# A change to a kernel

A Trainium2 kernel in raw Bass for eight cores. Each change is traced through the code before it is run; then its result is given, and at the end why.

## The inputs

From the reference program:

~~~python
D_MODEL = 1024
BATCH = 1
SEQ = 512
DEPTH = 2
DEC_BATCH = 8
DEC_SEQ = 4
PAST_LEN = 4096
PAGE_SIZE = 128
N_EVEN = (DEPTH + 1) // 2
N_ODD = DEPTH // 2
D_A = D_MODEL // 2
CONV_W = 31
D_B = D_MODEL // 2
POOL_WINDOWS = (2, 4, 8, 16)
N_POOL_GROUPS = len(POOL_WINDOWS)
POOL_G = D_B // N_POOL_GROUPS
MAX_WIN = max(POOL_WINDOWS)
D_C = D_MODEL
H_C = 8
DH_C = D_C // H_C
CHUNK = 128
D_FF = 4 * D_MODEL
N_MOD = 6
EPS = 1e-6
kernel_name = "hybrid_conv_pool_gmlp_decoder_step"
_drawn_inputs = setup_inputs
def setup_inputs(seed: int = 0) -> dict:
    key = jax.random.key(seed)
    ks = iter(jax.random.split(key, 40))
    f32 = jnp.float32
    nrm = lambda shape, s: jax.random.normal(next(ks), shape, f32) * s
    gain = lambda shape: 1.0 + nrm(shape, 0.1)
    return {
        "x_prompt": nrm((BATCH, SEQ, D_MODEL), 1.0),
        "x_sample": nrm((DEC_BATCH, DEC_SEQ, D_MODEL), 1.0),
        "c_prompt": nrm((BATCH, D_MODEL), 1.0),
        "c_sample": nrm((DEC_BATCH, D_MODEL), 1.0),
        "state_conv": nrm((N_EVEN, DEC_BATCH, CONV_W - 1, D_A), 0.5),
        "state_pool": nrm((N_EVEN, DEC_BATCH, MAX_WIN - 1, D_B), 1.0),
        "w_ada": nrm((DEPTH, D_MODEL, N_MOD * D_MODEL), 0.5 * D_MODEL ** -0.5),
        "b_ada": nrm((DEPTH, N_MOD * D_MODEL), 0.1),
        "g_mix": gain((DEPTH, D_MODEL)),
        "g_ffn": gain((DEPTH, D_MODEL)),
        "w_in_ab": nrm((N_EVEN, D_MODEL, 2 * D_A + D_B), D_MODEL ** -0.5),
        "w_dw": nrm((N_EVEN, CONV_W, D_A), CONV_W ** -0.5),
        "b_dw": nrm((N_EVEN, D_A), 0.02),
        "g_conv_ln": gain((N_EVEN, D_A)),
        "b_conv_ln": nrm((N_EVEN, D_A), 0.02),
        "w_pool": nrm((N_EVEN, N_POOL_GROUPS, POOL_G, POOL_G), POOL_G ** -0.5),
        "s_pool": gain((N_EVEN, D_B)),
        "w_out_ab": nrm((N_EVEN, D_A + D_B, D_MODEL), (D_A + D_B) ** -0.5),
        "w_in_c": nrm((N_ODD, D_MODEL, 2 * D_C), D_MODEL ** -0.5),
        "g_v_ln": gain((N_ODD, D_C)),
        "b_v_ln": nrm((N_ODD, D_C), 0.02),
        "w_spatial": nrm((N_ODD, H_C, CHUNK, CHUNK), CHUNK ** -0.5),
        "b_spatial": gain((N_ODD, H_C, CHUNK)),
        "w_out_c": nrm((N_ODD, D_C, D_MODEL), D_C ** -0.5),
        "w_ffn1": nrm((DEPTH, D_MODEL, D_FF), D_MODEL ** -0.5),
        "w_ffn2": nrm((DEPTH, D_FF, D_MODEL), D_FF ** -0.5),
        "g_final": gain((D_MODEL,)),
    }
def setup_inputs(seed=0):
    import zlib
    import numpy as np
    out = dict(_drawn_inputs(seed))
    spreads = {}
    factors = {'b_dw': 8.0, 'g_conv_ln': 3.177, 'b_conv_ln': 23.103, 'b_v_ln': 2.96, 's_pool': 2.822}
    for name, (base, spread) in spreads.items():
        noise = np.random.default_rng([zlib.crc32(name.encode()), seed]).standard_normal(out[name].shape)
        drawn = base * np.exp(spread * noise) if base else spread * noise
        out[name] = __import__('jax').numpy.asarray(drawn.astype(out[name].dtype))
    for name, factor in factors.items():
        out[name] = (out[name] * factor).astype(out[name].dtype)
    return out
~~~

## The kernel

This version passes the check below. Parts that the changes do not touch are left out, as marked.

~~~python
from contextlib import ExitStack
import numpy as np
import concourse.bass as bass
from concourse import mybir
ALU = mybir.AluOpType
ACT = mybir.ActivationFunctionType
F32 = mybir.dt.float32
F32R = mybir.dt.float32r
CORES = 8
P = 128
D = 1024
KT = D // P
SEQ, BATCH_S, SEQ_S = 512, 8, 4
PROMPT_CORES = SEQ // P
ROLES = (0, 4, 1, 5, 2, 6, 3, 7)
CORE_OF = [ROLES.index(role) for role in range(CORES)]
SEQS = BATCH_S // (CORES - PROMPT_CORES)
DA = D // 2
AT = DA // P
TAPS = 31
HIST = TAPS - 1
PHIST = 15
WINDOWS = (2, 4, 8, 16)
REACH = max(WINDOWS)
LATE = 3
FF = 4 * D
QUARTERS = FF // D
HEADS = 8
EPS = 1e-6
NMOD = 6
SH1, SC1, GT1, SH2, SC2, GT2 = range(NMOD)
KINDS = {SH1: 0, SC1: 1, SH2: 2, SC2: 3}
HALO = 32
SPLIT = 32
CONDS = 32
SECOND = SEQ_S + HIST
USED = SECOND + SEQ_S
LOADED, TAIL = 48, 32
GROUPS = 4
GW = D // GROUPS
BANK = 512
BLOCK = 2 * D
PITCH = BLOCK + 64
ROWS = 2 * P
RING = 11
AHEAD = 3
HALVES = 4
DVE_TILES = AT - 2
POOL_TILE, ACT_TILE = AT - 2, AT - 1
POOL_DIAGS, ACT_DIAGS = 2 * D // P, 8
CONV_STEPS = DVE_TILES * TAPS + 1
OUT_AB_ORDER = (2, 3, 0, 1)
V_GMIX, V_GFFN = 0, 2 * KT
V_BADA = 4 * KT
V_BDW = V_BADA + 2 * len(KINDS) * KT
V_WDW = V_BDW + AT
V_GCLN = V_WDW + TAPS * AT
V_BCLN, V_SPOOL = V_GCLN + AT, V_GCLN + 2 * AT
V_ALL = V_SPOOL + AT
E_C, E_VEC = 0, 2 * KT
E_IDENT = E_VEC + V_ALL
E_ALL = E_IDENT + P
C_SEL = 0
C_BAND = P
C_BAND_HALO = C_BAND + AT * P
C_MASK, C_MASK_HALO = C_BAND_HALO + AT * REACH, C_BAND_HALO + AT * REACH + 1
C_BS = C_MASK_HALO + 1
C_HIST = C_BS + HEADS
C_ALL = C_HIST + 2 * P
N_X, N_HALO, N_CONV, N_FFN0, N_ODD, N_V, N_FFN1, N_FINAL = range(8)
class Own:
    def __init__(self, eng, sem):
        self.eng, self.sem, self.n = eng, sem, 0
    def step(self, instruction):
        instruction.then_inc(self.sem, 1)
        self.n += 1
    def after(self):
        self.eng.wait_ge(self.sem, self.n)
def transposed_behind(order):
    return {order.index(("ffn2", layer, q, 0)) - 2: q for layer in (order[0][1],) for q in range(QUARTERS)}
def ffn_order(layer):
    steps = [("ffn1", 0), ("ffn1", 1), ("ffn2", 0), ("ffn1", 2), ("ffn2", 1), ("ffn1", 3), ("ffn2", 2), ("ffn2", 3)]
    return [(name, layer, q, c) for name, q in steps for c in range(4)]
def stream_order():
    def ada(layer, *kinds):
        return [("ada", layer, i, c) for i in kinds for c in range(4)]
    def four(name):
        return [(name, c) for c in range(4)]
    gate0, gate1, shift1, ffn0 = ada(0, GT1), ada(1, GT1), ada(1, SH1), ffn_order(0)
    late = [("late", c) for c in range(LATE)]
    out_ab = [("out_ab", c) for c in OUT_AB_ORDER]
    return [*ada(0, SC1, SH1), *four("in_ab"), ("in_pool", 0), ("in_pool", 1), *ada(0, SH2, SC2), *gate0[:1],
            *out_ab[:2], *gate0[1:], *out_ab[2:], *ada(0, GT2), *shift1[:2], *ffn0[:2], *shift1[2:], *ffn0[2:],
            *ada(1, SC1), *gate1[:2], *four("in_v")[:2], *gate1[2:], *four("in_v")[2:], *four("in_u"), *ada(1, SH2),
            *four("out_c"), *ada(1, SC2), *ada(1, GT2)[:1], *ffn_order(1), *late]
ORDER = stream_order()
BLOCK_OF = {name: n for n, name in enumerate(ORDER)}
SPLITS = [n for n, name in enumerate(ORDER) if name[0] not in ("ada", "late")]
SPLIT_OF = {ORDER[n]: s for s, n in enumerate(SPLITS)}
BY_BANK = (("out_ab", OUT_AB_ORDER[-1]), ("out_c", 3), *[("ffn2", layer, QUARTERS - 1, 3) for layer in range(2)])
# ... lines 101 to 109 left out
    def ffn(layer):
        f, t = (lambda q: (("f", layer, q), f"F{q % 2}")), (lambda q: [(("ft", layer, q, b), f"T{b}") for b in range(2)])
        return [f(0), f(1), *t(0), (("ffn", layer), "Y"), f(2), *t(1), f(3), *t(2), *t(3)]
# ... lines 113 to 126 left out
USE_OF = psum_uses()
# ... lines 128 to 145 left out
def full_counts():
    count, of = {}, {}
    for name, (region, _) in USE_OF.items():
        if last_block(name) is None:
            count[region] = count.get(region, 0) + 1
            of[name] = count[region]
    return of
FULL_OF = full_counts()
PIECES = [(N_X, 0), (N_X, 1), ("mix", "pooled"), ("mix", "convolved"), (N_FFN0, 0), (N_FFN0, 1),
          *[("ft", 0, q, b) for q in range(QUARTERS) for b in range(2)], (N_ODD, 0), (N_ODD, 1), ("yt", 0), ("yt", 1),
          (N_FFN1, 0), (N_FFN1, 1), *[("ft", 1, q, b) for q in range(QUARTERS) for b in range(2)]]
PIECE_OF = {name: n for n, name in enumerate(PIECES)}
MADE_OF = {name: n for n, name in enumerate([name for name in PIECES if name[0] == "mix" or
                                             name[0] in (N_FFN0, N_ODD, N_FFN1) and name[1] == 0 or name[0] == N_X])}
ADDED_OF = {n: i for i, n in enumerate((N_FFN0, N_ODD, N_FFN1, N_FINAL))}
STD_OF = {n: i for i, n in enumerate((N_X, N_HALO, N_CONV, N_V))}
MODULATED_OF = {n: i for i, n in enumerate((N_X, N_FFN0, N_ODD, N_FFN1))}
FIRST, SECOND_BANK = slice(0, BANK), slice(BANK, D)
GATED = ("out_ab", ("ffn", 0), "out_c", ("ffn", 1))
XN_OF = {n: i for i, n in enumerate((N_X, N_HALO, N_CONV, N_FFN0, N_ODD, N_FFN1))}
def decoder_step(nc, I, O):
    ctx = ExitStack()
    with ctx:
        def sb(name, shape, dt=F32, where=ctx):
            return where.enter_context(nc.sbuf_tensor(name, shape, dt))
        def sem(name):
            return ctx.enter_context(nc.semaphore(name))
# ... lines 173 to 181 left out
        gate_rows = sb("gate_rows", [P, 2, GW])
        gate_bias = sb("gate_bias", [P, 4, GW])
        broad = sb("broad", [P, 3, D])
        ws_t = sb("ws_t", [P, HEADS, P])
        w_pool = sb("w_pool", [P, AT, P])
        early = sb("early", [P, E_ALL])
        slot = sb("slot", [P, C_ALL])
        cT = sb("cT", [P, KT, CONDS])
        c_sig = sb("c_sig", [P, KT, 2])
        mod_t = sb("mod_t", [P, KT, CONDS])
        mod = sb("mod", [P, 2, len(KINDS), KT, 2])
# ... lines 193 to 198 left out
            hist = sb("hist", [P, D], where=zone)
# ... lines 200 to 211 left out
        rows = broad[0:1, :, :]
        conv_n = acc.rearrange("p j c -> p (j c)")
        pool_diag = gates.rearrange("p g (n c) -> p (g n) c", c=P)
        affine, affine_sig = sig.rearrange("p (j t) -> p j t", j=AT), d
        c_rows = early[:, E_C:E_C + 2 * KT].rearrange("p (k v) -> p k v", v=2)
        vec, ident = early[:, E_VEC:E_VEC + V_ALL], early[:, E_IDENT:E_IDENT + P]
        hist_halo = slot[:, C_HIST:C_HIST + 2 * P].rearrange("p (v n) -> p v n", v=2)
        g_v, b_v, g_final = [broad[:, i, :] for i in range(3)]
        psum = ctx.enter_context(nc.psum_tensor("psum", [P, 8, BANK], F32))
        region = {"F0": psum[:, 0:2, :], "F1": psum[:, 2:4, :], "T0": psum[:, 4:5, :], "T1": psum[:, 5:6, :],
                  "Y": psum[:, 6:8, :]}
        late_gates = psum[:, 2:6, :]
# ... lines 224 to 228 left out
        early_loaded, x_loaded, halo_loaded = sem("early_loaded"), sem("x_loaded"), sem("halo_loaded")
        slot_loaded = sem("slot_loaded")
        rows_loaded, hist_loaded, bias_loaded = sem("rows_loaded"), sem("hist_loaded"), sem("bias_loaded")
        pool_w_loaded, ws_loaded = sem("pool_w_loaded"), sem("ws_loaded")
        const_ready, zeroed, ws_masked = sem("const_ready"), sem("zeroed"), sem("ws_masked")
        dve_step, act_step = sem("dve_step"), sem("act_step")
        c_sigmoid, c_silu = sem("c_sigmoid"), sem("c_silu")
        var_ready, std_ready, xn_ready = sem("var_ready"), sem("std_ready"), sem("xn_ready")
        gate_rows_ready, gate_half = sem("gate_rows_ready"), sem("gate_half")
# ... lines 238 to 251 left out
        def at(name):
            return region[USE_OF[name][0]]
        def full(eng, name):
            n = last_block(name)
            if n is None:
                eng.wait_ge(psum_full[USE_OF[name][0]], FULL_OF[name])
            else:
                eng.wait_ge(block_used, n + 1)
        def raw_landed(eng, n):
            eng.wait_ge(raw_full[n % RING], 16 * (n // RING + 1))
        def parts_ready(eng, s, half):
            eng.wait_ge(lo_ready, 2 * s + half + 1)
        def freed(name):
            return psum_free[USE_OF[name][0]]
        def wide(ap):
            return ap.rearrange("p b n -> p (b n)")
        block = ctx.enter_context(nc.Block())
        @block.sync
        def _(sp):
            def slot_free(n):
                before = n - RING
                if before < 0:
                    return
                if ORDER[before] in SPLIT_OF and ORDER[before][0] not in ("in_ab", "in_pool"):
                    parts_ready(sp, SPLIT_OF[ORDER[before]], 1)
                else:
                    sp.wait_ge(block_used, before + 1)
            def stream(lo, hi):
                for n in range(lo, hi):
                    slot_free(n)
                    sp.dma_start(raw[:, n % RING, :], I["stream"][n, :, 0:BLOCK]).then_inc(raw_full[n % RING], 16)
            sp.dma_start(early[:, :], I["early"]).then_inc(early_loaded, 16)
            stream(0, 1)
            sp.dma_start(x[:, :], I["x"]).then_inc(x_loaded, 16)
            stream(1, 2)
            sp.dma_start(x_halo[:, :], I["x_halo"]).then_inc(halo_loaded, 16)
            stream(2, RING)
            sp.dma_start(slot[:, :], I["slot"]).then_inc(slot_loaded, 16)
            sp.wait_ge(zeroed, 2)
            sp.dma_start(hist[0:LOADED, :], I["hist"]).then_inc(hist_loaded, 16)
            stream(RING, RING + 3)
            for g in range(GROUPS):
                sp.dma_start(gate_bias[32 * g:32 * g + 2, :, :], I["gate_bias"][g]).then_inc(bias_loaded, 16)
            sp.dma_start(w_pool[:, :, :], I["w_pool"]).then_inc(pool_w_loaded, 16)
            sp.dma_start(rows[:, :, :], I["rows"]).then_inc(rows_loaded, 16)
            stream(RING + 3, 2 * RING)
            sp.dma_start(ws_t[:, :, :], I["ws_t"]).then_inc(ws_loaded, 16)
            stream(2 * RING, len(ORDER) - 1)
            n = len(ORDER) - 1
            slot_free(n)
            for half, landed in enumerate((raw_full[n % RING], late_second)):
                cols = slice(half * D, (half + 1) * D)
                sp.dma_start(raw[:, n % RING, cols], I["stream"][n, :, cols]).then_inc(landed, 16)
            sp.wait_ge(out_ready[0], 1)
            sp.dma_start(O["y"][:, FIRST], xn[:, FIRST]).then_inc(y_stored, 16)
            sp.wait_ge(y_stored, 16 * 2)
            sp.wait_ge(state_stored, 16 * 3)
            sp.wait_ge(v_stored, 16)
        @block.gpsimd
        def _(pool):
            g = nc.gpsimd
            g.memset(cT[:, :, :], 0.0).then_inc(const_ready, 1)
            g.memset(eps[:, :], EPS).then_inc(const_ready, 1)
            g.memset(ones[:, :], 1.0).then_inc(const_ready, 1)
            g.memset(hist[:, :], 0.0).then_inc(zeroed, 1)
            g.memset(gate_bias[:, :, :], 0.0).then_inc(zeroed, 1)
            pool.wait_ge(early_loaded, 16)
            for tap in range(TAPS):
                if tap >= POOL_DIAGS:
                    pool.wait_ge(pool_diag_used, tap - POOL_DIAGS + 1)
                w = V_WDW + tap * AT + POOL_TILE
                g.tensor_scalar(pool_diag[:, tap % POOL_DIAGS, :], ident, vec[:, w:w + 1], None, ALU.mult)\
                    .then_inc(pool_diag_ready, 1)
            pool.wait_ge(tok_ready, 4)
            g.dma_start(O["state"][0:LOADED, :], hist[0:LOADED, :]).then_inc(state_stored, 16)
            g.dma_start(O["state"][LOADED:LOADED + TAIL, :], hist[P - TAIL:P, :]).then_inc(state_stored, 16)
            g.dma_start(O["state_halo"], hist_halo[:, :, :]).then_inc(state_stored, 16)
            pool.wait_ge(ws_loaded, 16)
            g.affine_select(out=ws_t[:, :, :], in_=ws_t[:, :, :], compare_op=ALU.is_ge, fill=0.0, base=0,
                            pattern=[[0, HEADS], [1, P]], channel_multiplier=-1).then_inc(ws_masked, 1)
            pool.wait_ge(v_ready, 1)
            g.dma_start(O["v"], v[0:LOADED, :]).then_inc(v_stored, 16)
        @block.tensor
        def _(pe):
            def take(name):
                r_name, n = USE_OF[name]
                if n:
                    pe.wait_ge(psum_free[r_name], n)
                return region[r_name]
            def give(name, mm):
                mm.then_inc(psum_full[USE_OF[name][0]], 1)
            def piece_ready(name):
                pe.wait_ge(piece_lo, PIECE_OF[name] + 1)
            def transposes(name, src, rows_in):
                out = take(name)
                for i, ap in enumerate(src):
                    mm = nc.tensor.transpose(out[0:ap.shape[1], 0, i * rows_in:(i + 1) * rows_in], ap,
                                             ident[0:rows_in, 0:rows_in])
                give(name, mm)
            def norm_transposes(norm, src):
                pe.wait_ge(xn_ready, XN_OF[norm] + 1)
                for b in range(2):
                    transposes(("xt", norm, b), [src[:, k * P:(k + 1) * P] for k in range(4 * b, 4 * b + 4)], P)
            def broadcast(name, i):
                out = take(name)
                for b in range(2):
                    mm = nc.tensor.matmul(out[:, b, :], ones[:, :], rows[:, i, b * BANK:(b + 1) * BANK], start=True, stop=True)
                give(name, mm)
            def ada(layer, i, lo=0, hi=4):
                out = take(("ada", layer, i)) if lo == 0 else at(("ada", layer, i))
                for c in range(lo, hi):
                    n = BLOCK_OF[("ada", layer, i, c)]
                    raw_landed(pe, n)
                    for kk in range(2):
                        k = 2 * c + kk
                        for grp in range(GROUPS):
                            src = kk * D + grp * GW
                            mm = nc.tensor.matmul(out[32 * grp:32 * grp + 32, 0, 0:GW], cT[:, k, :],
                                                  raw[:, n % RING, src:src + GW], start=(k == 0), stop=(k == KT - 1 or (layer, i, k) == (1, GT2, 1)),
                                                  skip_group_check=True)
                    mm.then_inc(block_used, 1)
            def gate(layer, i, n):
                out = take(("gate", layer, i))
                pe.wait_ge(gate_rows_ready, n + 1)
                for grp in (0, 2, 1, 3):
                    if grp == 1:
                        pe.wait_ge(gate_half, n + 1)
                    part = slice(32 * grp, 32 * grp + 32)
                    mm = nc.tensor.matmul(out[:, grp // 2, grp % 2 * GW:(grp % 2 + 1) * GW], slot[part, C_SEL:C_SEL + P],
                                          gate_rows[part, n % 2, :], start=True, stop=True, skip_group_check=True)
                    if grp == 2:
                        mm.then_inc(gate_half, 1)
                give(("gate", layer, i), mm)
            def late_ada():
                out = take("late")
                for name in ("late_gate", "late_gate_2", "late_gate_3"):
                    take(name)
                def rows(n, k, half, src, width, first=False):
                    for grp in range(GROUPS):
                        at_ = src + grp * width
                        mm = nc.tensor.matmul(out[32 * grp:32 * grp + 32, half, 0:P], cT[:, k, :],
                                              raw[:, n % RING, at_:at_ + P], start=first, stop=(k == KT - 1),
                                              skip_group_check=True)
                    return mm
                def spread(half):
                    pe.wait_ge(late_rows, half + 1)
                    for grp in range(GROUPS):
                        part = slice(32 * grp, 32 * grp + 32)
                        mm = nc.tensor.matmul(late_gates[:, grp, half * P:(half + 1) * P], slot[part, C_SEL:C_SEL + P],
                                              gate_rows[part, 1, half * P:(half + 1) * P], start=True, stop=True,
                                              skip_group_check=True)
                    mm.then_inc(late_gate, 1)
# ... lines 404 to 441 left out
            def halo_product(name, out, k0, parts, first, last):
                n = BLOCK_OF[name]
                w = raw[:, n % RING, :].rearrange("p (k v g n) -> p k g v n", v=parts, g=GROUPS, n=P)
                kts = w.shape[1]
                for kk in range(kts):
                    for grp in range(GROUPS):
                        mm = nc.tensor.matmul(out[32 * grp:32 * grp + 32, 0:parts * P], h_halo[:, k0 + kk, :], w[:, kk, grp],
                                              start=(first and kk == 0), stop=(last and kk == kts - 1), skip_group_check=True)
                mm.then_inc(block_used, 1)
            def projection(name, act, behind=None):
                out = take(name)
                for c in range(4):
                    if behind and c == 2:
                        behind()
                    product((name, c), out, 2 * c, act, c == 0, c == 3)
# ... lines 457 to 481 left out
                            transposes(("ft", layer, q, b), parts, P)
            pe.wait_ge(c_silu, 1)
            ada(0, SC1)
            pe.wait_ge(early_loaded, 16)
            norm_transposes(N_X, xn)
            ada(0, SH1, 0, 2)
            pe.wait_ge(xn_ready, XN_OF[N_HALO] + 1)
# ... lines 489 to 508 left out
            def convolve(lo, hi):
                for tap in range(lo, hi):
                    first = HALO - HIST + tap
                    for bank, tile, matrix, n, ready, used in (
                            (0, POOL_TILE, pool_diag, POOL_DIAGS, pool_diag_ready, pool_diag_used),
                            (1, ACT_TILE, diag, ACT_DIAGS, diag_ready, diag_used)):
                        pe.wait_ge(ready, tap + 1)
                        mm = nc.tensor.matmul(conv[:, bank, 0:P], matrix[:, tap % n, :], a_ext[:, tile, first:first + P],
                                              start=(tap == 0), stop=(tap == TAPS - 1), skip_group_check=True)
                        if tap < TAPS - 1:
                            mm.then_inc(used, 1)
                        elif bank:
                            give("conv_pe", mm)
            pe.wait_ge(a_ready, 2)
            convolve(0, 4)
            out = take("pool_d")
            pe.wait_ge(tok_ready, 4)
            for i in range(AT):
                cols = slice(DA + i * P, DA + (i + 1) * P)
                nc.tensor.matmul(out[:, 0, i * P:(i + 1) * P], hist[:, cols], slot[:, C_BAND + i * P:C_BAND + (i + 1) * P],
                                 start=True, stop=False, skip_group_check=True)
                mm = nc.tensor.matmul(out[:, 0, i * P:i * P + REACH], hist_halo[:, 1, :],
                                      slot[:, C_BAND_HALO + i * REACH:C_BAND_HALO + (i + 1) * REACH], start=False, stop=True,
# ... lines 532 to 551 left out
                    mm = nc.tensor.transpose(out_n[:, bank, j * P:(j + 1) * P], conv_n[:, j * P:(j + 1) * P], ident)
            give("conv_n", mm)
            ada(0, GT1, 0, 1)
            piece_ready(("mix", "pooled"))
            out = take("out_ab")
            def mixer_product(i):
                c = OUT_AB_ORDER[i]
                product(("out_ab", c), out, 2 * c, (h_hi, h_lo), i == 0, i == 3)
# ... lines 560 to 581 left out
            projection("in_v", (h_hi, h_lo), lambda: ada(1, GT1, 2, 4))
            projection("in_u", (h_hi, h_lo))
            out = take("spatial")
            pe.wait_ge(ws_masked, 1)
            pe.wait_ge(v_ready, 1)
            for i in range(HEADS):
                mm = nc.tensor.matmul(out[:, i // 4, i % 4 * P:(i % 4 + 1) * P], ws_t[:, i, :], v[:, i * P:(i + 1) * P],
                                      start=True, stop=True, skip_group_check=True)
            give("spatial", mm)
            gate(1, GT1, 2)
# ... lines 592 to 604 left out
        def _(act):
            own = Own(act, act_step)
            sc = nc.scalar
            def half_hi(name, half):
                n, s = BLOCK_OF[name], SPLIT_OF[name]
                if s >= 2 and half == 0:
                    act.wait_ge(half_used, s - 1)
                elif s >= 2:
                    act.wait_ge(block_used, SPLITS[s - 2] + 1)
                raw_landed(act, n)
                sc.activation(w_hi[:, (2 * s + half) % HALVES, :], raw[:, n % RING, half * D:(half + 1) * D], ACT.Copy)\
                  .then_inc(hi_ready, 1)
            def weights_hi(name):
                for half in range(2):
                    half_hi(name, half)
            def four_hi(name, lo=0, hi=4):
                for c in range(lo, hi):
                    weights_hi((name, c))
            def table_of(function):
                own.step(sc.activation(stat[:, N_X, 19:20], eps[:, :], function))
                own.after()
            def std(norm):
                rows_in = HALO if norm == N_HALO else P
                act.wait_ge(var_ready, STD_OF[norm] + 1)
                sc.activation(stat[0:rows_in, norm, 15:16], stat[0:rows_in, norm, 14:15], ACT.Sqrt,
                              bias=eps[0:rows_in, :]).then_inc(std_ready, 1)
            def added_std(n, norm):
                act.wait_ge(x_added, 2 * n + 2)
                own.step(sc.activation(xn[:, :], x[:, :], ACT.Square, accum_out=stat[:, norm, 14:15]))
                own.after()
                sc.activation(stat[:, norm, 15:16], stat[:, norm, 14:15], ACT.Sqrt, scale=1.0 / D, bias=eps[:, :])\
                    .then_inc(added_ready, 1)
            def made_hi(dst, src, name):
                if name in MADE_OF:
                    act.wait_ge(piece_made, MADE_OF[name] + 1)
                sc.activation(dst, src, ACT.Copy).then_inc(piece_hi, 1)
            def norm_pieces_hi(layer, norm, sh, sc_):
                act.wait_ge(mod_ready, MODULATED_OF[norm] + 1)
# ... lines 643 to 651 left out
                for b in range(2):
                    made_hi(h_hi[:, 4 * b:4 * b + 4, :], h[:, 4 * b:4 * b + 4, :], (norm, b))
            def psum_pieces_hi(dst, names):
                for b, name in enumerate(names):
                    full(act, name)
                    sc.activation(dst[:, 4 * b:4 * b + 4, :].rearrange("p k t -> p (k t)"), at(name)[:, 0, :], ACT.Copy)\
                      .then_inc(piece_hi, 1)
            def copy_out(dst, name, signal=None):
                full(act, name)
                sc.activation(dst, wide(at(name)), ACT.Copy).then_inc(freed(name), 1)
            def ffn_hi(layer, lo, hi):
                for name in ffn_order(layer)[lo:hi]:
                    weights_hi(name)
            def diagonals(lo, hi):
                for tap in range(lo, hi):
                    if tap >= ACT_DIAGS:
                        act.wait_ge(diag_used, tap - ACT_DIAGS + 1)
                    w = V_WDW + tap * AT + ACT_TILE
                    sc.activation(diag[:, tap % ACT_DIAGS, :], ident, ACT.Copy, scale=vec[:, w:w + 1]).then_inc(diag_ready, 1)
            def ffn(layer):
                order = ffn_order(layer)
                behind = transposed_behind(order)
                for n in range(len(order)):
# ... lines 675 to 690 left out
                    if n + AHEAD < len(order):
                        weights_hi(order[n + AHEAD])
            act.wait_ge(early_loaded, 16)
            sc.activation(c_sig[:, :, :], c_rows[:, :, :], ACT.Sigmoid).then_inc(c_sigmoid, 1)
            act.wait_ge(const_ready, 3)
# ... lines 696 to 705 left out
            sc.activation(sig[:, :], at("in_ab")[:, 1, :], ACT.Sigmoid).then_inc(sig_ready, 1)
            sc.activation(sig_halo[:, :], at("in_ab_halo")[:, 0, P:2 * P], ACT.Sigmoid).then_inc(sig_ready, 1)
            half_hi(("in_pool", 1), 1)
            diagonals(0, 4)
            full(act, "a_t")
            sc.activation(a_ext[:, :, HALO:HALO + P], at("a_t")[:, 0, :].rearrange("p (j t) -> p j t", j=AT), ACT.Copy)\
              .then_inc(a_ready, 1)
# ... lines 713 to 794 left out
        def _(dve):
            own = Own(dve, dve_step)
            dv = nc.vector
            def half_lo(name, half):
                n, s = BLOCK_OF[name], SPLIT_OF[name]
                dve.wait_ge(hi_ready, 2 * s + half + 1)
                buf = (2 * s + half) % HALVES
                dv.tensor_tensor(w_lo[:, buf, :], raw[:, n % RING, half * D:(half + 1) * D],
                                 w_hi[:, buf, :].bitcast(F32), ALU.subtract).then_inc(lo_ready, 1)
            def weights_lo(name):
                for half in range(2):
                    half_lo(name, half)
            def four_lo(name, lo=0, hi=4):
                for c in range(lo, hi):
                    weights_lo((name, c))
            def moments(norm, halves):
                rows_in = halves[0].shape[0]
                for b, src in enumerate(halves):
                    own.step(dv.bn_stats(stat[0:rows_in, norm, 6 * b:6 * b + 6], src))
            def joined(norm, count, rows_in=P):
                own.after()
                own.step(dv.bn_aggr(stat[0:rows_in, norm, 12:14], stat[0:rows_in, norm, 0:6 * count]))
                own.after()
            def mean_square(norm, rows_in=P):
                joined(norm, 2, rows_in)
                mean, var, out = [stat[0:rows_in, norm, i:i + 1] for i in (12, 13, 14)]
                dv.scalar_tensor_tensor(out, mean, mean, var, ALU.mult, ALU.add).then_inc(var_ready, 1)
            def variance(norm, halves):
                moments(norm, halves)
                joined(norm, len(halves))
                dv.tensor_copy(stat[:, norm, 14:15], stat[:, norm, 13:14]).then_inc(var_ready, 1)
            def inverse_root(norm, rows_in=P):
                if norm in ADDED_OF:
                    dve.wait_ge(added_ready, ADDED_OF[norm] + 1)
                else:
                    dve.wait_ge(std_ready, STD_OF[norm] + 1)
                own.step(dv.reciprocal(stat[0:rows_in, norm, 16:17], stat[0:rows_in, norm, 15:16]))
                own.after()
                return stat[0:rows_in, norm, 16:17]
            def normalise(norm, dst, src, rows_in=P):
                dv.tensor_scalar(dst, src, inverse_root(norm, rows_in), None, ALU.mult).then_inc(xn_ready, 1)
            def modulation(layer, i):
                name, kind = ("ada", layer, i), KINDS[i]
                full(dve, name)
                own.after()
                dv.transpose(mod_t.rearrange("p k c -> p (k c)"), at(name)[:, 0, 0:GW]).then_inc(freed(name), 1)
                dve.wait_ge(freed(name), USE_OF[name][1] + 1)
                dst = mod[:, layer, kind]
# ... lines 843 to 849 left out
            def gate(layer, i, n):
                name = ("ada", layer, i)
                full(dve, name)
                dv.tensor_tensor(gate_rows[:, n % 2, :], at(name)[:, 0, 0:GW], gate_bias[:, n, :], ALU.add)\
                  .then_inc(gate_rows_ready, 1)
                dve.wait_ge(gate_rows_ready, n + 1)
                dve.sem_inc(freed(name), 1)
            def modulated(layer, norm, sh, sc):
# ... lines 858 to 872 left out
                dve.sem_inc(piece_made, 1)
            def piece(dst_lo, src, dst_hi, name):
                dve.wait_ge(piece_hi, PIECE_OF[name] + 1)
                return dv.tensor_tensor(dst_lo, src, dst_hi.bitcast(F32), ALU.subtract).then_inc(piece_lo, 1)
            def norm_pieces_lo(norm):
                for b in range(2):
                    k = slice(4 * b, 4 * b + 4)
                    piece(h_lo[:, k, :], h[:, k, :], h_hi[:, k, :], (norm, b))
            def psum_pieces_lo(lo, hi, names):
                for b, name in enumerate(names):
                    k = slice(4 * b, 4 * b + 4)
                    piece(lo[:, k, :].rearrange("p k t -> p (k t)"), at(name)[:, 0, :],
                          hi[:, k, :].rearrange("p k t -> p (k t)"), name)
                    dve.wait_ge(piece_lo, PIECE_OF[name] + 1)
                    dve.sem_inc(freed(name), 1)
            def add(cols):
                dv.tensor_tensor(x[:, cols], x[:, cols], xn[:, cols], ALU.add).then_inc(x_added, 1)
# ... lines 890 to 893 left out
                def product(cols):
                    out = wide(at(name))
                    own.step(dv.tensor_tensor(xn[:, cols], out[:, cols], gates[:, n % 2, cols], ALU.mult))
# ... lines 897 to 905 left out
                def rows(half):
                    cols = slice(half * P, (half + 1) * P)
                    dve.wait_ge(late_full, half + 1)
                    dv.tensor_tensor(gate_rows[:, 1, cols], at("late")[:, half, 0:P], gate_rows[:, 1, cols], ALU.add)\
                      .then_inc(late_rows, 1)
                def product(half, cols):
                    dve.wait_ge(sum_copied, half + 1)
                    dve.wait_ge(late_gate, half + 1)
                    own.step(dv.tensor_tensor(xn[:, cols].rearrange("p (g n) -> p g n", g=GROUPS),
                                              late_gates[:, :, half * P:(half + 1) * P],
                                              xn[:, cols].rearrange("p (g n) -> p g n", g=GROUPS), ALU.mult))
                    own.after()
# ... lines 918 to 923 left out
            def ffn_lo(layer, lo, hi):
                for name in ffn_order(layer)[lo:hi]:
                    weights_lo(name)
            def ffn(layer):
                order = ffn_order(layer)
                behind = transposed_behind(order)
                for n in range(len(order)):
                    if n in behind:
                        q = behind[n]
                        lo, hi = (h_lo, h_hi) if q == QUARTERS - 1 else (ft_lo, ft_hi)
                        psum_pieces_lo(lo, hi, [("ft", layer, q, b) for b in range(2)])
                    if n + AHEAD < len(order):
                        weights_lo(order[n + AHEAD])
                    if layer == 0 and n == 0:
                        modulation(1, SH1)
# ... lines 939 to 948 left out
            normalise(N_HALO, x_halo[:, :], x_halo[:, :], HALO)
            dve.wait_ge(early_loaded, 16)
            modulation(0, SC1)
            own.after()
# ... lines 953 to 984 left out
            half_lo(("in_pool", 1), 0)
            dve.wait_ge(slot_loaded, 16)
            dve.wait_ge(hist_loaded, 16)
            parts = ((hist[:, 0:DA], hist[:, DA:D], slot[:, C_MASK:C_MASK + 1], sig, "in_ab", DA),
                     (hist_halo[:, 0, :], hist_halo[:, 1, :], slot[:, C_MASK_HALO:C_MASK_HALO + 1], sig_halo, "in_ab_halo", P))
            for i, (past, _, mask, sigmoid, name, cols) in enumerate(parts):
                dve.wait_ge(sig_ready, i + 1)
                dv.tensor_tensor(sigmoid[:, :], at(name)[:, 0, 0:cols], sigmoid[:, :], ALU.mult).then_inc(freed(name), 1)
                dve.wait_ge(freed(name), USE_OF[name][1] + 1)
                dv.scalar_tensor_tensor(past, sigmoid[:, :], mask, past, ALU.mult, ALU.add).then_inc(tok_ready, 1)
            half_lo(("in_pool", 1), 1)
            def convolve(lo, hi):
                for tap in range(lo, hi):
                    for j in range(DVE_TILES):
                        n = tap * DVE_TILES + j
                        src = a_ext[:, j, HALO - HIST + tap:HALO - HIST + tap + P]
                        w = vec[:, V_WDW + tap * AT + j:V_WDW + tap * AT + j + 1]
                        if tap == 0:
                            dv.tensor_scalar(acc[:, j, :], src, w, vec[:, V_BDW + j:V_BDW + j + 1], ALU.mult, ALU.add)\
                              .then_inc(conv_step, 1)
                        else:
                            dve.wait_ge(conv_step, n - DVE_TILES + 1)
                            dv.scalar_tensor_tensor(acc[:, j, :], src, w, acc[:, j, :], ALU.mult, ALU.add)\
                              .then_inc(conv_step, 1)
# ... lines 1009 to 1012 left out
            for i, (_, past, mask, _, _, cols) in enumerate(parts):
                dv.scalar_tensor_tensor(past, at("in_pool")[:, i, 0:cols], mask, past, ALU.mult, ALU.add).then_inc(tok_ready, 1)
            dve.wait_ge(tok_ready, 4)
            dve.sem_inc(freed("in_pool"), 1)
# ... lines 1017 to 1043 left out
            modulation(0, SC2)
            dve.wait_ge(bias_loaded, 16 * GROUPS)
            gate(0, GT1, 0)
            weights_lo(("out_ab", 1))
# ... lines 1048 to 1099 left out
def build_program():
    nc = bass.Bass("TRN2", target_bir_lowering=False)
    ins = {"stream": [len(ORDER), P, PITCH], "early": [P, E_ALL], "x": [P, D], "x_halo": [HALO, D], "slot": [P, C_ALL],
           "rows": [1, 3, D], "hist": [LOADED, D],
           "gate_bias": [GROUPS, 2, 4, GW], "w_pool": [P, AT, P], "ws_t": [P, HEADS, P]}
    outs = {"y": [P, D], "state": [LOADED + TAIL, D], "state_halo": [P, 2, P], "v": [LOADED, D]}
    I = {n: nc.dram_tensor(f"in_{n}", s, F32, kind="ExternalInput").ap() for n, s in ins.items()}
    O = {n: nc.dram_tensor(f"out_{n}", s, F32, kind="ExternalOutput").ap() for n, s in outs.items()}
    decoder_step(nc, I, O)
    return nc
def halves_by_group(a):
    return a.reshape(*a.shape[:-1], 2, GROUPS, P).swapaxes(-3, -2).reshape(*a.shape[:-1], D)
# ... lines 1112 to 1145 left out
def by_channel(a):
    a = a.reshape(-1, P)
    return a.T
def slot_constants(core):
    s = np.zeros((P, C_ALL), np.float32)
    for g in range(GROUPS):
        s[32 * g, C_SEL:C_SEL + SPLIT] = 1.0
        s[32 * g + 1, C_SEL + SPLIT:C_SEL + P] = 1.0
    for g, w in enumerate(WINDOWS):
        for t in range(P):
            count = min(w, t + 1) if core == 0 else w
            for src in range(t - w + 1, t + 1):
                value = 1.0 / count - (1.0 if src == t else 0.0)
                if src >= 0:
                    s[src, C_BAND + g * P + t] = value
                else:
                    s[HALO * g + HALO + src, C_BAND_HALO + g * REACH + t] = value
    if core < PROMPT_CORES:
        s[:, C_MASK] = 1.0
        s[:, C_MASK_HALO] = 1.0 if core else 0.0
    else:
        s[0:SEQ_S, C_MASK] = 1.0
        s[SECOND:USED, C_MASK] = 1.0
    return s
def kernel(**inputs):
# ... lines 1171 to 1177 left out
    vec = np.ascontiguousarray(np.concatenate(
        [by_channel(w["g_mix"]), by_channel(w["g_ffn"]),
         *[by_channel(b_ada[layer, i]) for layer in range(2) for i in KINDS],
         *[by_channel(w[n][0]) for n in ("b_dw", "w_dw", "g_conv_ln", "b_conv_ln", "s_pool")]], axis=1))
    rows = np.ascontiguousarray(np.stack([w["g_v_ln"][0], w["b_v_ln"][0], w["g_final"]]).reshape(1, 3, D))
    bias = np.stack([*b_ada[0, [GT1, GT2]], b_ada[1, GT1], halves_by_group(b_ada[1, GT2])]).reshape(4, GROUPS, GW)
    gate_bias = np.ascontiguousarray(np.repeat(bias.transpose(1, 0, 2)[:, None], 2, axis=1))
    w_pool = np.ascontiguousarray(w["w_pool"][0].transpose(1, 0, 2))
# ... lines 1186 to 1188 left out
    for core in ROLES:
        x, x_halo = np.zeros((P, D), f32), np.zeros((HALO, D), f32)
        hist, hist_halo = np.zeros((LOADED, D), f32), np.zeros((HALO, D), f32)
        slot = slot_constants(core)
# ... lines 1193 to 1211 left out
            c_rows = w["c_sample"][s0:s0 + SEQS]
        slot[:, C_HIST:] = hist_halo.reshape(HALO, 2, GROUPS, P).transpose(2, 0, 1, 3).reshape(P, 2 * P)
        c = c_rows.reshape(2, KT, P).transpose(2, 1, 0).reshape(P, 2 * KT)
        early = np.ascontiguousarray(np.concatenate([c, vec, np.eye(P, dtype=f32)], axis=1))
        maps.append({"in_stream": stream, "in_early": early, "in_x": x, "in_x_halo": x_halo, "in_slot": slot,
                     "in_rows": rows, "in_hist": hist, "in_gate_bias": gate_bias, "in_w_pool": w_pool, "in_ws_t": ws_t})
    by_core = run_bass_kernel_spmd(build_program(), maps, core_ids=list(range(CORES))).results
    res = [by_core[core] for core in CORE_OF]
    y_prompt = np.concatenate([res[c]["out_y"] for c in range(PROMPT_CORES)])[None]
# ... lines 1221 to 1236 left out
~~~

## The check

Each version is built for the chip and then run in the instruction-level simulator with its race detector on. The run must end, and the outputs must be finite and agree with the reference within bounds. A version can fail by a data race, a semaphore race, a deadlock, NaN or inf, wrong values, a read of memory that it has not written, or a refusal by the build. The simulator fills memory that was never written with NaN and refuses most reads of bytes that still belong to an earlier tile.

## Change 1, to the kernel above

~~~diff
--- before.py
+++ after.py
@@ -58,11 +58,9 @@
 V_BCLN, V_SPOOL = V_GCLN + AT, V_GCLN + 2 * AT
 V_ALL = V_SPOOL + AT
 E_C, E_VEC = 0, 2 * KT
-E_IDENT = E_VEC + V_ALL
-E_ALL = E_IDENT + P
-C_SEL = 0
-C_BAND = P
-C_BAND_HALO = C_BAND + AT * P
+E_ALL = E_VEC + V_ALL
+C_EDGE = 0
+C_BAND_HALO = C_EDGE + AT * REACH
 C_MASK, C_MASK_HALO = C_BAND_HALO + AT * REACH, C_BAND_HALO + AT * REACH + 1
 C_BS = C_MASK_HALO + 1
 C_HIST = C_BS + HEADS
@@ -182,10 +180,13 @@
         gate_rows = sb("gate_rows", [P, 2, GW])
         gate_bias = sb("gate_bias", [P, 4, GW])
         broad = sb("broad", [P, 3, D])
-        ws_t = sb("ws_t", [P, HEADS, P])
+        ws_t = sb("ws_t", [P, 2, HEADS, P // 2])
         w_pool = sb("w_pool", [P, AT, P])
         early = sb("early", [P, E_ALL])
         slot = sb("slot", [P, C_ALL])
+        ident = sb("ident", [P, P])[:, :]
+        sel = sb("sel", [P, P])
+        band = sb("band", [P, AT, P])
         cT = sb("cT", [P, KT, CONDS])
         c_sig = sb("c_sig", [P, KT, 2])
         mod_t = sb("mod_t", [P, KT, CONDS])
@@ -214,7 +215,7 @@
         pool_diag = gates.rearrange("p g (n c) -> p (g n) c", c=P)
         affine, affine_sig = sig.rearrange("p (j t) -> p j t", j=AT), d
         c_rows = early[:, E_C:E_C + 2 * KT].rearrange("p (k v) -> p k v", v=2)
-        vec, ident = early[:, E_VEC:E_VEC + V_ALL], early[:, E_IDENT:E_IDENT + P]
+        vec = early[:, E_VEC:E_VEC + V_ALL]
         hist_halo = slot[:, C_HIST:C_HIST + 2 * P].rearrange("p (v n) -> p v n", v=2)
         g_v, b_v, g_final = [broad[:, i, :] for i in range(3)]
         psum = ctx.enter_context(nc.psum_tensor("psum", [P, 8, BANK], F32))
@@ -231,7 +232,8 @@
         rows_loaded, hist_loaded, bias_loaded = sem("rows_loaded"), sem("hist_loaded"), sem("bias_loaded")
         pool_w_loaded, ws_loaded = sem("pool_w_loaded"), sem("ws_loaded")
         const_ready, zeroed, ws_masked = sem("const_ready"), sem("zeroed"), sem("ws_masked")
-        dve_step, act_step = sem("dve_step"), sem("act_step")
+        dve_step, act_step, pool_step = sem("dve_step"), sem("act_step"), sem("pool_step")
+        ident_ready, sel_ready, band_ready = sem("ident_ready"), sem("sel_ready"), sem("band_ready")
         c_sigmoid, c_silu = sem("c_sigmoid"), sem("c_silu")
         var_ready, std_ready, xn_ready = sem("var_ready"), sem("std_ready"), sem("xn_ready")
         gate_rows_ready, gate_half = sem("gate_rows_ready"), sem("gate_half")
@@ -295,7 +297,8 @@
             sp.dma_start(w_pool[:, :, :], I["w_pool"]).then_inc(pool_w_loaded, 16)
             sp.dma_start(rows[:, :, :], I["rows"]).then_inc(rows_loaded, 16)
             stream(RING + 3, 2 * RING)
-            sp.dma_start(ws_t[:, :, :], I["ws_t"]).then_inc(ws_loaded, 16)
+            sp.dma_start(ws_t[:, 1, :, :], I["ws_late"]).then_inc(ws_loaded, 16)
+            sp.dma_start(ws_t[0:P // 2, 0, :, :], I["ws_early"]).then_inc(ws_loaded, 16)
             stream(2 * RING, len(ORDER) - 1)
             n = len(ORDER) - 1
             slot_free(n)
@@ -310,13 +313,41 @@
         @block.gpsimd
         def _(pool):
             g = nc.gpsimd
+            own = Own(pool, pool_step)
+            def kept(dst, keys, base, by_row, fill):
+                own.after()
+                return g.affine_select(out=dst, in_=dst, compare_op=ALU.is_ge, fill=fill, base=base, pattern=keys,
+                                       channel_multiplier=by_row)
+            def late_constants():
+                own.step(g.memset(sel[:, :], 0.0))
+                for i in range(GROUPS):
+                    own.after()
+                    own.step(g.memset(sel[32 * i:32 * i + 2, SPLIT:], 1.0))
+                    own.after()
+                    own.step(g.memset(sel[32 * i:32 * i + 1, SPLIT:], 0.0))
+                    g.memset(sel[32 * i:32 * i + 1, 0:SPLIT], 1.0).then_inc(sel_ready, 1)
+                for i, w in enumerate(WINDOWS):
+                    own.step(g.memset(band[:, i, :], 1.0 / w))
+                    own.step(kept(band[:, i, :], [[1, P]], -1, -1, 1.0 / w - 1.0))
+                    own.step(kept(band[:, i, :], [[1, P]], 0, -1, 0.0))
+                    own.step(kept(band[:, i, :], [[-1, P]], w - 1, 1, 0.0))
+                own.after()
+                pool.wait_ge(slot_loaded, 16)
+                edge = slot[:, C_EDGE:C_EDGE + AT * REACH].rearrange("p (i t) -> p i t", i=AT)
+                g.tensor_copy(band[:, :, 0:REACH], edge).then_inc(band_ready, 1)
             g.memset(cT[:, :, :], 0.0).then_inc(const_ready, 1)
             g.memset(eps[:, :], EPS).then_inc(const_ready, 1)
             g.memset(ones[:, :], 1.0).then_inc(const_ready, 1)
+            own.step(g.memset(ident[:, :], 1.0))
+            own.step(kept(ident[:, :], [[1, P]], 0, -1, 0.0))
+            kept(ident[:, :], [[-1, P]], 0, 1, 0.0).then_inc(ident_ready, 1)
             g.memset(hist[:, :], 0.0).then_inc(zeroed, 1)
             g.memset(gate_bias[:, :, :], 0.0).then_inc(zeroed, 1)
             pool.wait_ge(early_loaded, 16)
+            pool.wait_ge(ident_ready, 1)
             for tap in range(TAPS):
+                if tap == POOL_DIAGS:
+                    late_constants()
                 if tap >= POOL_DIAGS:
                     pool.wait_ge(pool_diag_used, tap - POOL_DIAGS + 1)
                 w = V_WDW + tap * AT + POOL_TILE
@@ -326,9 +357,12 @@
             g.dma_start(O["state"][0:LOADED, :], hist[0:LOADED, :]).then_inc(state_stored, 16)
             g.dma_start(O["state"][LOADED:LOADED + TAIL, :], hist[P - TAIL:P, :]).then_inc(state_stored, 16)
             g.dma_start(O["state_halo"], hist_halo[:, :, :]).then_inc(state_stored, 16)
-            pool.wait_ge(ws_loaded, 16)
-            g.affine_select(out=ws_t[:, :, :], in_=ws_t[:, :, :], compare_op=ALU.is_ge, fill=0.0, base=0,
-                            pattern=[[0, HEADS], [1, P]], channel_multiplier=-1).then_inc(ws_masked, 1)
+            g.memset(ws_t[P // 2:P, 0, :, :], 0.0).then_inc(ws_masked, 1)
+            pool.wait_ge(ws_loaded, 16 * 2)
+            for half, rows_in in enumerate((P // 2, P)):
+                part = ws_t[0:rows_in, half, :, :]
+                g.affine_select(out=part, in_=part, compare_op=ALU.is_ge, fill=0.0, base=half * (P // 2),
+                                pattern=[[0, HEADS], [1, P // 2]], channel_multiplier=-1).then_inc(ws_masked, 1)
             pool.wait_ge(v_ready, 1)
             g.dma_start(O["v"], v[0:LOADED, :]).then_inc(v_stored, 16)
         @block.tensor
@@ -377,7 +411,7 @@
                     if grp == 1:
                         pe.wait_ge(gate_half, n + 1)
                     part = slice(32 * grp, 32 * grp + 32)
-                    mm = nc.tensor.matmul(out[:, grp // 2, grp % 2 * GW:(grp % 2 + 1) * GW], slot[part, C_SEL:C_SEL + P],
+                    mm = nc.tensor.matmul(out[:, grp // 2, grp % 2 * GW:(grp % 2 + 1) * GW], sel[part, :],
                                           gate_rows[part, n % 2, :], start=True, stop=True, skip_group_check=True)
                     if grp == 2:
                         mm.then_inc(gate_half, 1)
@@ -397,7 +431,7 @@
                     pe.wait_ge(late_rows, half + 1)
                     for grp in range(GROUPS):
                         part = slice(32 * grp, 32 * grp + 32)
-                        mm = nc.tensor.matmul(late_gates[:, grp, half * P:(half + 1) * P], slot[part, C_SEL:C_SEL + P],
+                        mm = nc.tensor.matmul(late_gates[:, grp, half * P:(half + 1) * P], sel[part, :],
                                               gate_rows[part, 1, half * P:(half + 1) * P], start=True, stop=True,
                                               skip_group_check=True)
                     mm.then_inc(late_gate, 1)
@@ -482,7 +516,7 @@
                             transposes(("ft", layer, q, b), parts, P)
             pe.wait_ge(c_silu, 1)
             ada(0, SC1)
-            pe.wait_ge(early_loaded, 16)
+            pe.wait_ge(ident_ready, 1)
             norm_transposes(N_X, xn)
             ada(0, SH1, 0, 2)
             pe.wait_ge(xn_ready, XN_OF[N_HALO] + 1)
@@ -523,9 +557,10 @@
             convolve(0, 4)
             out = take("pool_d")
             pe.wait_ge(tok_ready, 4)
+            pe.wait_ge(band_ready, 1)
             for i in range(AT):
                 cols = slice(DA + i * P, DA + (i + 1) * P)
-                nc.tensor.matmul(out[:, 0, i * P:(i + 1) * P], hist[:, cols], slot[:, C_BAND + i * P:C_BAND + (i + 1) * P],
+                nc.tensor.matmul(out[:, 0, i * P:(i + 1) * P], hist[:, cols], band[:, i, :],
                                  start=True, stop=False, skip_group_check=True)
                 mm = nc.tensor.matmul(out[:, 0, i * P:i * P + REACH], hist_halo[:, 1, :],
                                       slot[:, C_BAND_HALO + i * REACH:C_BAND_HALO + (i + 1) * REACH], start=False, stop=True,
@@ -552,6 +587,7 @@
                     mm = nc.tensor.transpose(out_n[:, bank, j * P:(j + 1) * P], conv_n[:, j * P:(j + 1) * P], ident)
             give("conv_n", mm)
             ada(0, GT1, 0, 1)
+            pe.wait_ge(sel_ready, GROUPS)
             piece_ready(("mix", "pooled"))
             out = take("out_ab")
             def mixer_product(i):
@@ -582,10 +618,10 @@
             projection("in_v", (h_hi, h_lo), lambda: ada(1, GT1, 2, 4))
             projection("in_u", (h_hi, h_lo))
             out = take("spatial")
-            pe.wait_ge(ws_masked, 1)
+            pe.wait_ge(ws_masked, 3)
             pe.wait_ge(v_ready, 1)
             for i in range(HEADS):
-                mm = nc.tensor.matmul(out[:, i // 4, i % 4 * P:(i % 4 + 1) * P], ws_t[:, i, :], v[:, i * P:(i + 1) * P],
+                mm = nc.tensor.matmul(out[:, i // 4, i % 4 * P:(i % 4 + 1) * P], ws_t[:, :, i, :], v[:, i * P:(i + 1) * P],
                                       start=True, stop=True, skip_group_check=True)
             give("spatial", mm)
             gate(1, GT1, 2)
@@ -706,6 +742,7 @@
             sc.activation(sig[:, :], at("in_ab")[:, 1, :], ACT.Sigmoid).then_inc(sig_ready, 1)
             sc.activation(sig_halo[:, :], at("in_ab_halo")[:, 0, P:2 * P], ACT.Sigmoid).then_inc(sig_ready, 1)
             half_hi(("in_pool", 1), 1)
+            act.wait_ge(ident_ready, 1)
             diagonals(0, 4)
             full(act, "a_t")
             sc.activation(a_ext[:, :, HALO:HALO + P], at("a_t")[:, 0, :].rearrange("p (j t) -> p j t", j=AT), ACT.Copy)\
@@ -1101,7 +1138,8 @@
     nc = bass.Bass("TRN2", target_bir_lowering=False)
     ins = {"stream": [len(ORDER), P, PITCH], "early": [P, E_ALL], "x": [P, D], "x_halo": [HALO, D], "slot": [P, C_ALL],
            "rows": [1, 3, D], "hist": [LOADED, D],
-           "gate_bias": [GROUPS, 2, 4, GW], "w_pool": [P, AT, P], "ws_t": [P, HEADS, P]}
+           "gate_bias": [GROUPS, 2, 4, GW], "w_pool": [P, AT, P], "ws_late": [P, HEADS, P // 2],
+           "ws_early": [P // 2, HEADS, P // 2]}
     outs = {"y": [P, D], "state": [LOADED + TAIL, D], "state_halo": [P, 2, P], "v": [LOADED, D]}
     I = {n: nc.dram_tensor(f"in_{n}", s, F32, kind="ExternalInput").ap() for n, s in ins.items()}
     O = {n: nc.dram_tensor(f"out_{n}", s, F32, kind="ExternalOutput").ap() for n, s in outs.items()}
@@ -1148,16 +1186,13 @@
     return a.T
 def slot_constants(core):
     s = np.zeros((P, C_ALL), np.float32)
-    for g in range(GROUPS):
-        s[32 * g, C_SEL:C_SEL + SPLIT] = 1.0
-        s[32 * g + 1, C_SEL + SPLIT:C_SEL + P] = 1.0
     for g, w in enumerate(WINDOWS):
-        for t in range(P):
+        for t in range(REACH):
             count = min(w, t + 1) if core == 0 else w
             for src in range(t - w + 1, t + 1):
                 value = 1.0 / count - (1.0 if src == t else 0.0)
                 if src >= 0:
-                    s[src, C_BAND + g * P + t] = value
+                    s[src, C_EDGE + g * REACH + t] = value
                 else:
                     s[HALO * g + HALO + src, C_BAND_HALO + g * REACH + t] = value
     if core < PROMPT_CORES:
@@ -1212,9 +1247,10 @@
             c_rows = w["c_sample"][s0:s0 + SEQS]
         slot[:, C_HIST:] = hist_halo.reshape(HALO, 2, GROUPS, P).transpose(2, 0, 1, 3).reshape(P, 2 * P)
         c = c_rows.reshape(2, KT, P).transpose(2, 1, 0).reshape(P, 2 * KT)
-        early = np.ascontiguousarray(np.concatenate([c, vec, np.eye(P, dtype=f32)], axis=1))
+        early = np.ascontiguousarray(np.concatenate([c, vec], axis=1))
         maps.append({"in_stream": stream, "in_early": early, "in_x": x, "in_x_halo": x_halo, "in_slot": slot,
-                     "in_rows": rows, "in_hist": hist, "in_gate_bias": gate_bias, "in_w_pool": w_pool, "in_ws_t": ws_t})
+                     "in_rows": rows, "in_hist": hist, "in_gate_bias": gate_bias, "in_w_pool": w_pool, "in_ws_late": np.ascontiguousarray(ws_t[:, :, P // 2:]),
+                     "in_ws_early": np.ascontiguousarray(ws_t[:P // 2, :, :P // 2])})
     by_core = run_bass_kernel_spmd(build_program(), maps, core_ids=list(range(CORES))).results
     res = [by_core[core] for core in CORE_OF]
     y_prompt = np.concatenate([res[c]["out_y"] for c in range(PROMPT_CORES)])[None]
~~~

### Trace

1. Hunks in order.
- Constants: `E_IDENT`, `C_SEL`, `C_BAND` go. `C_EDGE` = 0 and `C_BAND_HALO` = 64.
- Allocation: `ws_t` becomes `[P, 2, HEADS, 64]`. `ident`, `sel`, `band` are new tensors, and `ident` is no longer a view of `early`.
- Semaphores `pool_step`, `ident_ready`, `sel_ready`, `band_ready` are new.
- SP: two `ws_t` loads, each adding 16 to `ws_loaded`.
- Pool: builds `ident` first, then `sel` and `band` at tap 16; one memset and two selects on `ws_t`.
- PE: `sel[part, :]` in both gate products, `band[:, i, :]` in the pool product, `ws_t[:, :, i, :]` as stationary, and new waits.
- ACT: `act.wait_ge(ident_ready, 1)` before `diagonals(0, 4)`.
- Host: new input names and shapes, edge columns only.

2. Offsets. `slot`: edge 0 to 63, halo band 64 to 127, masks at 128 and 129, `C_BS` = 130, `C_HIST` = 138, `C_ALL` = 394. `early`: 16 + 236 = 252 columns, which matches host `[c, vec]`. Bytes per partition: `slot` loses 576 x 4 = 2304 and `early` loses 512; the new tensors add 512 + 512 + 2048 = 3072. Net growth is 256 bytes. The full total cannot be formed because several allocations are left out.

3. `ident` values. `own.step(g.memset(ident[:, :], 1.0))` makes the pool count 1. `kept(..., [[1, P]], 0, -1, 0.0)` first runs `own.after()` (wait 1), then keeps t - p >= 0. The step makes 2. The third call waits for 2, keeps p - t >= 0 and increments `ident_ready`. Only the diagonal holds 1. Is any Pool read-after-write left open? Python evaluates `kept` before `step`, so each wait precedes its select; the reader in the tap loop sits behind `pool.wait_ge(ident_ready, 1)`.

4. Other readers of `ident`. PE's first printed use is `norm_transposes(N_X, xn)`, directly behind `pe.wait_ge(ident_ready, 1)`. `ada(0, SC1)` before it reads `cT` and `raw` only. The removed PE wait on `early_loaded` guarded the identity; the printed PE operands name neither `vec` nor `c_rows`. ACT reads `ident` in `diagonals`, first called after its new wait, and `vec` there after its earlier `act.wait_ge(early_loaded, 16)`.

5. `sel` by hand. The whole tensor is zeroed as a step. For i = 0: after; rows 0,1 columns 32..127 become 1; after; row 0 columns 32..127 become 0; row 0 columns 0..31 become 1, with `sel_ready` 1. For i = 1 the same happens at rows 32,33, and for i = 3 at rows 96,97, with `sel_ready` 4. Result: row 32g is 1 on 0..31 and row 32g+1 is 1 on 32..127, as the removed host loop gave. The start partitions are 0, 32, 64, 96.

6. Does `sel_ready` = 4 cover the clearing of row 96, columns 32..127? That memset increments `pool_step`, not `sel_ready`, and is not awaited before the last `sel` memset. On `sel_ready` alone the order would rest on Pool completion order. PE however passes `pe.wait_ge(band_ready, 1)` earlier in its program. `band_ready` comes from a copy issued after `own.after()` calls whose count includes that clearing step. All `sel` writes are therefore explicitly ordered before PE's first `sel` use, provided no gate call precedes; the first `gate_rows` write on DVE is `gate(0, GT1, 0)`, and PE's `ada(0, GT1, 0, 1)` stands right before the `sel_ready` wait, so the gate transfer follows.

7. `band` by hand, w = 4. Fill 0.25. Select base -1: t - p - 1 >= 0 keeps 0.25, else -0.75. Second: t < p becomes 0, so t = p holds -0.75. Third: 3 + p - t >= 0 kept, so t = p+4 becomes 0. Columns t with sources t-3..t remain, the host formula for t >= 16. At w = 16, t = 15 the count is already 16 even on core 0, so overwriting t = 0..15 from the edge is sufficient. Edge rows with src >= 0 are written at `C_EDGE + g * REACH + t`, the order that `"p (i t) -> p i t"` reads. Each select waits for the step before it, and the copy waits for all.

8. Could the Pool read of the edge race with slot writers? It waits for `slot_loaded` 16. DVE writes `hist_halo` at columns 138..393, and the copy reads 0..63, so the bytes are disjoint. PE reads the halo band after `tok_ready` 4, behind DVE's `slot_loaded` wait.

9. Deadlock at tap 16? Taps 0..15 need only `early_loaded` and `ident_ready`. `late_constants` then needs `slot_loaded`. SP issues slot after `stream(2, RING)`, blocks 2..10, where `before < 0` returns at once. SP's next wait, `zeroed` 2, is given before the taps. PE runs `convolve(0, 4)` and then waits for `tok_ready` 4 and `band_ready` 1, neither of which needs tap 16. Afterwards Pool waits for `pool_diag_used` 1, given by PE tap 0. No cycle forms.

10. `ws_t`. SP loads all rows of half 1 from `[P, 8, 64]` and rows 0..63 of half 0 from `[64, 8, 64]`; host slices `ws_t[:, :, 64:]` and `ws_t[:64, :, :64]` fit, taking the left-out host array as `[P, HEADS, P]`, as before. Two DMAs share `ws_loaded`; the Trainium skill's DMA page warns that only the full count proves landing, and the wait is 32, the total. Pool zeroes rows 64..127 of half 0, disjoint from both DMAs. Selects: half 0, t' - p >= 0 on rows 0..63; half 1, 64 + t' - p >= 0 on 128 rows. Together they equal the old mask, the zeroed block being p >= 64 > t. `ws_masked` reaches 3, and PE waits for 3.

11. Is `ws_t[:, :, i, :]` legal as stationary? It is `[128, 2, 64]`, steps 512 and 1 elements, 128 columns in query order, with dim 0 on partitions. The Trainium skill's SBUF page describes operands as partition from dim 0 plus later element steps, which this obeys; step 512 stays inside the row of 1024 elements. A similar multi-dimensional moving operand, `w[:, kk, grp]`, is printed against a flat output. Whether the builder accepts it on the stationary side is not printed; no rule against it is known.

12. The `sel` and `gate_rows` operands both start at partition 32*grp with 32 rows, and all of `sel` is written, so no NaN enters. Pool's new instructions touch SBUF only. Names agree: `in_ws_late` and `in_ws_early` appear in `ins` and in `maps`.

13. Weighing. No fault was found. The riskiest access is PE's read of `sel`, closed by `pe.wait_ge(band_ready, 1)` together with `pe.wait_ge(sel_ready, GROUPS)`; next is the split stationary operand. Residual doubt lies in the builder's treatment of that operand, the unseen space total and unseen lines. The forecast is a pass.

Verdict before the run: it passes the check (chance of passing: 85 in 100).

### Result

The version was refused by the build.

~~~text
AssertionError: matmul: the stationary operand (lhsT) lowers to [[1024, 128], [512, 2], [1, 64]], which must be a [K, M] pattern with exactly one free dimension (got 3 dims including the partition dim); slice or rearrange lhsT so its free dims merge (the compiler back end: "RHS AP can only have one free dimension")
  line 1254, in kernel: by_core = run_bass_kernel_spmd(build_program(), maps, core_ids=list(range(CORES))).results
  line 1146, in build_program: decoder_step(nc, I, O)
  line 368, in decoder_step: @block.tensor
  line 624, in _: mm = nc.tensor.matmul(out[:, i // 4, i % 4 * P:(i % 4 + 1) * P], ws_t[:, :, i, :], v[:, i * P:(i + 1) * P],
~~~

## Trying a fix

The message names line 624, the spatial product: `ws_t[:, :, i, :]` lowers to [[1024, 128], [512, 2], [1, 64]], and a stationary operand may have one free dimension. Change 1 allocated `ws_t` as `[P, 2, HEADS, P // 2]`, so one head's 128 columns are two runs of 64, spaced HEADS * 64 = 512 apart; 512 is not 64, so they cannot merge. Step 11 of the trace computed these strides but inferred legality from a moving operand. A repair can put a head's halves side by side while keeping both short loads. Restoring `[P, HEADS, P]` does that: each load, the memset and each select address column slices, and PE reads `ws_t[:, i, :]`, steps 1 over 128. Splitting the product into 64-column matmuls would add instructions. The new stationary operand `sel[part, :]` already has one free dimension.

~~~diff
--- before.py
+++ after.py
@@ -181,5 +181,5 @@
         gate_bias = sb("gate_bias", [P, 4, GW])
         broad = sb("broad", [P, 3, D])
-        ws_t = sb("ws_t", [P, 2, HEADS, P // 2])
+        ws_t = sb("ws_t", [P, HEADS, P])
         w_pool = sb("w_pool", [P, AT, P])
         early = sb("early", [P, E_ALL])
@@ -298,6 +298,6 @@
             sp.dma_start(rows[:, :, :], I["rows"]).then_inc(rows_loaded, 16)
             stream(RING + 3, 2 * RING)
-            sp.dma_start(ws_t[:, 1, :, :], I["ws_late"]).then_inc(ws_loaded, 16)
-            sp.dma_start(ws_t[0:P // 2, 0, :, :], I["ws_early"]).then_inc(ws_loaded, 16)
+            sp.dma_start(ws_t[:, :, P // 2:P], I["ws_late"]).then_inc(ws_loaded, 16)
+            sp.dma_start(ws_t[0:P // 2, :, 0:P // 2], I["ws_early"]).then_inc(ws_loaded, 16)
             stream(2 * RING, len(ORDER) - 1)
             n = len(ORDER) - 1
@@ -358,8 +358,8 @@
             g.dma_start(O["state"][LOADED:LOADED + TAIL, :], hist[P - TAIL:P, :]).then_inc(state_stored, 16)
             g.dma_start(O["state_halo"], hist_halo[:, :, :]).then_inc(state_stored, 16)
-            g.memset(ws_t[P // 2:P, 0, :, :], 0.0).then_inc(ws_masked, 1)
+            g.memset(ws_t[P // 2:P, :, 0:P // 2], 0.0).then_inc(ws_masked, 1)
             pool.wait_ge(ws_loaded, 16 * 2)
             for half, rows_in in enumerate((P // 2, P)):
-                part = ws_t[0:rows_in, half, :, :]
+                part = ws_t[0:rows_in, :, half * (P // 2):(half + 1) * (P // 2)]
                 g.affine_select(out=part, in_=part, compare_op=ALU.is_ge, fill=0.0, base=half * (P // 2),
                                 pattern=[[0, HEADS], [1, P // 2]], channel_multiplier=-1).then_inc(ws_masked, 1)
@@ -622,5 +622,5 @@
             pe.wait_ge(v_ready, 1)
             for i in range(HEADS):
-                mm = nc.tensor.matmul(out[:, i // 4, i % 4 * P:(i % 4 + 1) * P], ws_t[:, :, i, :], v[:, i * P:(i + 1) * P],
+                mm = nc.tensor.matmul(out[:, i // 4, i % 4 * P:(i % 4 + 1) * P], ws_t[:, i, :], v[:, i * P:(i + 1) * P],
                                       start=True, stop=True, skip_group_check=True)
             give("spatial", mm)
~~~

The operand becomes 128 partitions by 128 adjacent columns, which the builder accepted before the change. Space stays at 1024 elements per partition, and the counts 32 and 3 stay. The new risk is that loads, memset and selects now interleave within a row: the memset's bytes are disjoint from those of the loads and selects, but a detector working by bounding ranges would object. The build stopped before the run, so faults in `sel`, `band` or `ident` could still show. The trace's orderings hold up, so a pass is likely. Chance of passing: 86 in 100.

The patched version failed with a data race.

~~~text
RaceCondition: Serialization hazard (Pool instruction with Q7 core 0 writing SBUF partitions 96-111 then Pool instruction with Q7 core 6 writing SBUF partitions 96-111): the earlier instruction is Pool instruction #41 and engine Pool is only synchronized with Pool instructions through #39 when the current instruction issues; two Q7 cores both reading, or both writing, the same 16 SBUF partitions at the same time can corrupt data and hang the Pool engine (seen on trn2 hardware). Make the Pool engine wait for the earlier instruction's completion before it issues the current one.
Earlier instruction:
I-373 :  PL Memset out=[dt.float32@sel_set+12288:[[128, 1], [1, 32]]] mode=Const constant=1065353216  update:S[sel_ready]++1
Current instruction:
I-374 :  PL Memset out=[dt.float32@band_set:[[512, 128], [1, 128]]] mode=Const constant=1056964608  update:S[pool_step]++1
~~~

### A second try, on top of the first

The run shows that the first try cured the stationary operand; another fault of change 1, which the refusal hid, now appears. Pool instruction #41 is the last `sel` memset, at partition 96, so Q7 core 0 writes partitions 96-111. The next, `g.memset(band[:, i, :], 1.0 / w)`, starts at partition 0 and gives 96-111 to core 6. The last wait reaches #39; the row clearing and #41 are uncovered, although the bytes differ. The repair waits for both before `band`. The same slip stands twice at the `ws_t` memset: it starts at partition 64, behind `tensor_scalar` writes of 128 partitions whose last completion Pool never awaits, and before the 128-row select of half 1. Waits for `pool_diag_ready` at TAPS and `ws_masked` at 1 separate them, without altering either increment total.

~~~diff
--- before.py
+++ after.py
@@ -327,4 +327,6 @@
                     own.step(g.memset(sel[32 * i:32 * i + 1, SPLIT:], 0.0))
                     g.memset(sel[32 * i:32 * i + 1, 0:SPLIT], 1.0).then_inc(sel_ready, 1)
+                own.after()
+                pool.wait_ge(sel_ready, GROUPS)
                 for i, w in enumerate(WINDOWS):
                     own.step(g.memset(band[:, i, :], 1.0 / w))
@@ -358,5 +360,7 @@
             g.dma_start(O["state"][LOADED:LOADED + TAIL, :], hist[P - TAIL:P, :]).then_inc(state_stored, 16)
             g.dma_start(O["state_halo"], hist_halo[:, :, :]).then_inc(state_stored, 16)
+            pool.wait_ge(pool_diag_ready, TAPS)
             g.memset(ws_t[P // 2:P, :, 0:P // 2], 0.0).then_inc(ws_masked, 1)
+            pool.wait_ge(ws_masked, 1)
             pool.wait_ge(ws_loaded, 16 * 2)
             for half, rows_in in enumerate((P // 2, P)):
~~~

Every change of start partition on Pool now has a completion wait where 16-partition blocks are shared. Inside the `sel` loop the whole-tensor memset is awaited, and successive groups use different blocks. The new waits count only increments issued earlier by Pool itself: 11, 4, 31 and 1, so no cycle can form. The masked values are unchanged. The interleaved `ws_t` accesses and the later readers of `band` have not yet been shown to run; that leaves some doubt, but a pass is likely. Chance of passing: 88 in 100.

The patched version passed the check.

The run confirms both tries together; the patched version was not run on a chip. The patch cures both faults and keeps the split loads and the generated constants. It gives up Pool running on into `band` and across the `ws_t` memset. The waits on `pool_diag_ready` and on `ws_masked` at 1 answer no message, and no run tested them alone. The first try's "The trace's orderings hold up" is false: Pool's own order lacked a wait.

## Why change 1 failed

Two rules decide. The first comes from the message, which quotes the compiler back end: a stationary operand has exactly one free dimension. The general operand layout on the Trainium skill's SBUF page has several step/count pairs, but that is no evidence that the stationary side may use more than one of them. Before the change `ws_t[:, i, :]` had 128 adjacent columns.

The second rule is that a Pool compute instruction counts its Q7 cores from the start partition of its operand. Two instructions with different starts can therefore put two cores on the same 16 partitions. By the message, that is a hazard when both cores read or both write there at the same time, even where their bytes are disjoint. The Trainium skill's GPSIMD page adds that consecutive Pool instructions are no barrier between the cores, so the completion of the earlier one has to be awaited. Before the change every printed Pool compute instruction started at partition 0, which gave each block of 16 partitions one fixed core. The memsets at 32, 64 and 96 ended that.

The trace in hindsight. Step 11 went wrong. It formed the right pattern, "`[128, 2, 64]`, steps 512 and 1 elements", and then let it through on "no rule against it is known". Its support was the general operand layout and `w[:, kk, grp]`, which is a moving operand in `halo_product` and shows nothing about the other side. Printed stationary operands such as `cT[:, k, :]`, `sel[part, :]`, `matrix[:, tap % n, :]` and the old `ws_t[:, i, :]` each have one free dimension. That contrast should have kept the question open and lowered the 85.

Steps 5 and 6 held the facts of the second fault. Step 5 listed the start partitions 0, 32, 64 and 96, and step 6 saw that the clearing of row 96 was not awaited before the last `sel` memset. Step 6 then asked only whether PE reads complete data, which the passing run bears out, and not which cores Pool's next memset uses. Step 10 compared the `ws_t` memset's bytes with the two DMAs, but not its start partition with those of the Pool instructions around it. Step 13 therefore ranked PE's read of `sel` as the riskiest access and left Pool's own order unweighed.

The offsets in step 2, the band arithmetic in step 7 and the mask arithmetic in step 10 recount correctly. The patched version keeps those values and passes.

To carry over. When a change splits or reorders the layout of a matmul's stationary tensor, write out the sliced operand's step and count pairs and check that the free dimensions merge into one; a multi-dimensional moving operand is no evidence for the stationary side. When it adds Pool instructions with another start partition, work out which core serves each block of 16 partitions. Where the core differs and both instructions read or both write the block, the earlier one has to be complete before the later one issues, disjoint bytes included. A write and a read of the same bytes by different cores need that wait as well.
